# A change to a kernel

A Trainium2 kernel in raw Bass. Each change is traced through the code before it is run; then its result is given, and at the end why.

## The inputs

From the reference program:

~~~python
D_MODEL = 1024
BATCH = 1
SEQ = 256
DEPTH = 2
CTX_LEN = 256
GRID_W = 64
EPS = 1e-6
BR_WIDTH = D_MODEL // 2
N_BRANCH = 3
DA_SUB = 64
DA_VDIM = 2 * DA_SUB
DA_HEADS = BR_WIDTH // DA_VDIM
DA_QK = DA_HEADS * 2 * DA_SUB
BLOCK_Q = 128
ROPE_BASE = 10000.0
ROPE_NF = DA_SUB // 4
HY_WIDTH = BR_WIDTH
HY_SHORT = 3
HY_BANDS = 16
HY_EMB = 1 + 2 * HY_BANDS
HY_HIDDEN = 64
HY_TARGET = 1e-2
HY_FAST_DECAY = 0.3
HY_SLOW_DECAY = 1.5
HY_MIN_DECAY = math.log(HY_TARGET) / HY_SLOW_DECAY
HY_MAX_DECAY = math.log(HY_TARGET) / HY_FAST_DECAY
GM_WIDTH = BR_WIDTH
GM_GROUPS = 8
GM_CHUNK = 128
COL_K = 0
COL_V = COL_K + DA_QK
COL_Q = COL_V + BR_WIDTH
COL_GA = COL_Q + DA_QK
COL_HY = COL_GA + BR_WIDTH
COL_GB = COL_HY + 3 * HY_WIDTH
COL_GM = COL_GB + BR_WIDTH
COL_GC = COL_GM + 2 * GM_WIDTH
COL_MG = COL_GC + BR_WIDTH
COL_END = COL_MG + N_BRANCH * D_MODEL
DEPTH_2 = 1
HEAD_DIM = 64
ROPE_DIM = HEAD_DIM // 4
ROPE_THETA = 500000.0
NORM_EPS = 1e-6
ATTN_SCALE = HEAD_DIM ** -0.5
def setup_inputs(seed=0):
    out = dict(first_inputs(seed))
    for name, value in second_inputs(seed + 1).items():
        if name != "x":
            out[name + "_2"] = value
    return out
def setup_inputs(seed=0):
    import zlib
    import numpy as np
    out = dict(_drawn_inputs(seed))
    spreads = {}
    factors = {'ada_b': 2.77,
     'da_lambda': 6.628,
     'da_subln': 5.5,
     'hy_short_b': 3.892,
     'gm_ln_g': 8.0,
     'gm_ln_b': 8.0,
     'gm_bs': 3.044,
     'nsa_q_gain_2': 6.534,
     'nsa_kc_gain_2': 8.0,
     'nsa_ks_gain_2': 8.0,
     'nsa_kw_gain_2': 8.0,
     'nsa_pe_k_2': 8.0,
     'nsa_pe_v_2': 3.997,
     'moba_q_gain_2': 6.482,
     'moba_k_gain_2': 7.4,
     'g_ple_2': 3.849}
    for name, (base, spread) in spreads.items():
        noise = np.random.default_rng([zlib.crc32(name.encode()), seed]).standard_normal(out[name].shape)
        drawn = base * np.exp(spread * noise) if base else spread * noise
        out[name] = __import__('jax').numpy.asarray(drawn.astype(out[name].dtype))
    for name, factor in factors.items():
        out[name] = (out[name] * factor).astype(out[name].dtype)
    return out
~~~

## The kernel

This version passes the check below. Parts that the changes do not touch are left out, as marked.

~~~python
import math
import numpy as np
import concourse.bass as bass
from concourse import mybir
F32 = mybir.dt.float32
F32R = mybir.dt.float32r
I32 = mybir.dt.int32
ACT = mybir.ActivationFunctionType
ALU = mybir.AluOpType
AXX = mybir.AxisListType.X
P = 128
D = 1024
KT = D // P
TOK = 256
ALL = 2 * TOK
BR = 512
BT = BR // P
HEADS = 4
DEPTH = 2
EPS = 1e-6
RAW = 4
SPLIT = 4
AHEAD = 2
# ... lines 24 to 27 left out
EARLY_SEL = 10
KEPT_SEL = 6
# ... lines 30 to 35 stand in the diff
FT = D_FF // P
NCMP = 15
# ... lines 38 to 50 left out
QUAD = [(0, 0), (0, 1), (1, 0), (1, 1), (0, 2), (1, 2), (2, 0), (2, 1), (2, 2), (0, 3), (1, 3), (2, 3), (3, 0), (3, 1), (3, 2), (3, 3)] + \
# ... lines 52 to 54 left out
    for _ in range(3):
        scale = 2.0 ** (8 - math.ceil(math.log2(rest)))
        part = math.floor(rest * scale) / scale
# ... lines 58 to 67 left out
        self.t, self.kind, self.l, self.j, self.n, self.use = t, kind, l, j, n, use
def plan():
    tiles, extra, uses = [], {}, 0
    def add(kind, l, j, n, banks):
        nonlocal uses
        tiles.append(Tile(len(tiles), kind, l, j, n, uses))
        uses += banks
    def ada_part(l, g, qs):
# ... lines 76 to 78 left out
                tiles[-1].use = next(T.use for T in reversed(tiles) if T.kind == "ada" and T.j == (g, 0))
        if qs[-1] == 3:
            nonlocal uses
            extra["ada", l, g] = uses
            uses += 1
# ... lines 84 to 92 stand in the diff
        for g in range(4):
            tiles[-1 - g].use = tiles[-1].use
# ... lines 95 to 101 stand in the diff
                add(kind, l, j, n if kind == "q" else ALL, 1)
        rows("v", l, 4, ALL)
# ... lines 104 to 176 left out
    return tiles, extra
POOLED = ("x0", ("out", 0), ("out", 1), "g_ffn")
# ... lines 179 to 184 stand in the diff
        self.tiles, self.extra = plan()
        self.first = {}
        for T in self.tiles:
            self.first.setdefault((T.kind, T.l), T.t)
        self.sems, self.count, self.table, self.dry = {}, {}, {}, True
        self.memory()
        M, G = self.M, self.G
# ... lines 192 to 196 left out
    def mark(self, sem, *key):
        self.count[sem] = self.count.get(sem, 0) + 1
        if self.dry:
            assert key not in self.table, key
            self.table[key] = (sem, self.count[sem])
            return None, 1
        assert self.table[key] == (sem, self.count[sem]), key
        return self.sems[sem], 1
    def at(self, *key):
        if self.dry:
            return None, 0
        sem, value = self.table[key]
        return self.sems[sem], value
    def landing(self, name):
        if self.dry:
            assert name not in self.table
            self.table[name] = 16
            return None, 16
        return self.sems["in_" + name], 16
    def landed(self, name):
        if self.dry:
            return None, 0
        return self.sems["in_" + name], self.table[name]
    def also(self, *key):
# ... lines 221 to 231 stand in the diff
        nc, sb = self.nc, self.sb
        self.G = [nc.alloc_psum_tensor(f"gemm_bank{i}", [P, 512], F32) for i in range(4)]
        self.M = [nc.alloc_psum_tensor(f"misc_bank{i}", [P, 512], F32) for i in range(4)]
        self.raw = sb("raw", [P, RAW, 1024])
        self.whi = sb("whi", [P, SPLIT, 1024], F32R)
        self.wlo = sb("wlo", [P, SPLIT, 1024], F32R)
        self.x = sb("x", [P, KT, ALL])
        at = nc.sbuf_base
        self.hhi = sb("hhi", [P, KT, ALL], F32R)
        self.branch_out = nc.alloc_sbuf_tensor_at("branch_out", [P, KT, ALL], F32, offset=at)
        self.hlo = sb("hlo", [P, KT, ALL], F32R)
        at = nc.sbuf_base
        self.arena = sb("arena", [P, 24, ALL])
        self.arena_r = nc.alloc_sbuf_tensor_at("arena_r", [P, 24, ALL], F32R, offset=at)
        at = nc.sbuf_base
        self.y = sb("y", [P, 12, ALL])
        self.y_r = nc.alloc_sbuf_tensor_at("y_r", [P, 12, ALL], F32R, offset=at)
        self.tmp = sb("tmp", [P, 5, ALL])
        self.shared = sb("shared", [P, 2048])
        self.stat = sb("stat", [P, 40])
        self.sq_sum = sb("sq_sum", [P, ALL])
        self.hy_rs = sb("hy_rs", [P, BT])
        self.cond_w = sb("cond_w", [P, KT, 32])
# ... lines 255 to 261 stand in the diff
        self.cmp_xl = sb("cmp_xl", [P, 16, 2 * NCMP], F32R)
        self.cmp_hid = sb("cmp_hid", [P, 2, 2 * NCMP])
# ... lines 264 to 267 left out
        self.const_a = sb("const_a", [P, sum(c for _, _, c in CONST_A)])
        self.const_b = sb("const_b", [P, sum(c for _, _, c in CONST_B)])
        self.c = {}
        for whole, parts in ((self.const_0, CONST_0), (self.const_a, CONST_A), (self.const_b, CONST_B)):
            at = 0
            for name, rows, cols in parts:
                self.c[name] = whole[0:rows, at:at + cols]
                at += cols
# ... lines 276 to 282 stand in the diff
        self.dft = self.shared[:, 0:512].rearrange("p (a n) -> p a n", a=2)
# ... lines 284 to 330 left out
    def pe_bank(self, use):
        if use >= 4:
            self.pe.wait_ge(*self.at("evac", use - 4))
        return self.G[use % 4]
# ... lines 335 to 337 left out
            self.pe.wait_ge(*self.at("tile_lo", T.t))
# ... lines 339 to 347 left out
            self.pe.wait_ge(*self.at("tile_lo", T.t))
# ... lines 349 to 355 left out
    def pe_feature(self, T, bank, hi, lo, begun=None, col=0):
        at = TOK if T.kind in ("ffg", "ffu") else 0
        h_hi, h_lo = (self.mh, self.ml) if T.kind == "wout" else (self.hhi, self.hlo)
# ... lines 359 to 367 left out
    def pe_tiles(self, n):
        for _ in range(n):
            self.pe_tile(self.tiles[self.pe_next])
            self.pe_next += 1
    def pe_tile(self, T):
# ... lines 373 to 375 left out
        kind, j = T.kind, T.j
        if kind == "ada":
            pe.wait_ge(*self.raw_landed(T.t))
        else:
            pe.wait_ge(*self.at("tile_lo", T.t))
        if kind == "ada":
# ... lines 382 to 392 stand in the diff
            m = self.pe_feature(T, self.G[j % 2], hi, lo)
        elif kind in ("k", "q", "hy", "gu", "gate", "esel", "zc", "head", "wout", "wout2", "ffu", "pgate"):
# ... lines 395 to 398 left out
        elif kind in ("v", "gv", "vm", "vsg"):
# ... lines 400 to 443 left out
                pe.wait_ge(*self.at("evac", self.tiles[T.t - 1].use))
# ... lines 445 to 448 left out
        elif kind == "pproj":
            if j == 0:
                pe.wait_ge(*self.at("ple_lo"))
            for o in range(4):
                if j == 0:
                    pe.wait_ge(*self.at("down_r", 4 + o))
                for k in range(2):
                    c = slice((o * 2 + k) * P, (o * 2 + k + 1) * P)
                    t = slice(k * TOK, (k + 1) * TOK)
# ... lines 458 to 469 stand in the diff
        if T.j == 2:
            self.pe.wait_ge(*self.at("rstd", "g_ffn"))
        return self.M[T.use % 4]
    def pe_sum(self, stage, k, n, first=None, last=None):
        if stage in POOLED:
            if k == KT - 1:
                self.pe_pooled(stage, n)
            return
        first, last = k == 0 if first is None else first, k == KT - 1 if last is None else last
        self.pe.wait_ge(*self.at("sq", stage, k))
        self.pe.matmul(self.sum_bank.get(stage, self.M[0])[:, 0:n], self.c["mean_all"], self.tmp[:, k % 2, 0:n], start=first, stop=last).then_inc(*self.mark("pe_sum", "summed", stage, k))
    def pe_pooled(self, stage, n):
        bank = self.sum_bank.get(stage, self.M[0])[:, 0:n]
# ... lines 483 to 486 left out
    def hid(self, l):
        return self.tmp[0:64, 3, 0:TOK] if l else self.y[0:64, 0, 0:TOK]
    def pe_hidden(self, l, s):
        pe, c = self.pe, self.c
        hid = self.hid(l)
        if s:
            pe.wait_ge(*self.at("hid", l, 0))
        pe.matmul(self.M[1][0:64, 0:TOK], c[f"hy_w{s + 1}{l}"], hid if s else c["hy_z"], start=True, stop=True).then_inc(*self.mark("pe_filter", "hid_mm", l, s))
    def pe_taps(self, l):
        pe, hid = self.pe, self.hid(l)
        pe.wait_ge(*self.at("hid", l, 1))
        pe.wait_ge(*self.landed(f"hy_w3{l}"))
        for part in range(2):
# ... lines 500 to 508 left out
    def pe_tap_norm(self, l):
        pe, sq = self.pe, self.tap_rows(l)[1][:, 0, :]
# ... lines 511 to 523 left out
        for part in range(2):
# ... lines 525 to 528 left out
    def pe_front(self):
        pe = self.pe
# ... lines 531 to 550 stand in the diff
                pe.wait_ge(*self.at("tile_lo", T.t))
                self.pe_bank(T.use)
            if k == n:
                pe.wait_ge(*self.at("h", T.l, k))
                n += 1
# ... lines 556 to 562 stand in the diff
        self.pe.wait_ge(*self.at("sq", ("res", 0, s), k))
        self.pe.matmul(self.M[0][:, self.half(s)], self.c["mean_all"], self.tmp[:, k % 2, self.half(s)], start=(k == 0), stop=(k == KT - 1)).then_inc(*self.mark("pe_sum", "summed", ("res", 0, s), k))
    def pe_cross_queries(self, tiles):
        n = 0
        for step, (i, k) in enumerate(QUAD):
            T = tiles[i]
            if k == 0:
                self.pe.wait_ge(*self.at("tile_lo", T.t))
# ... lines 571 to 581 left out
            self.pe.wait_ge(*self.at("tile_lo", T.t))
# ... lines 583 to 615 left out
            pe.wait_ge(*self.at("evac", self.tiles[self.first[kind, l]].use + j % 4))
# ... lines 617 to 666 left out
                    pe.wait_ge(*self.at("evac", self.tiles[self.first["v", l]].use + 3))
# ... lines 668 to 793 left out
        for _ in range(count):
# ... lines 795 to 828 left out
        tiles = ((j, 6), (j, 7), (8 + j, 12 + j))
        for first, second in ((2, 0), (0, 1), (1, 2)) if i else ((0, 0), (1, 1), (2, 2)):
# ... lines 831 to 854 left out
        pe, mm, bank, n = self.pe, self.pe.matmul, self.pair_banks[p % 2][0], i + 1
# ... lines 856 to 862 left out
        for kind in range(2):
# ... lines 864 to 924 left out
        pe.wait_ge(*self.at("evac", self.tiles[self.first["vsg", 2]].use + 1))
# ... lines 926 to 964 left out
        self.pe_next = 0
# ... lines 966 to 974 left out
    def act_root(self, stage, n):
        self.act.wait_ge(*self.at("summed", stage, KT - 1))
        self.act.activation(self.tmp[:, 2, 0:n], self.sum_bank.get(stage, self.M[0])[:, 0:n], ACT.Sqrt, bias=self.c["eps"]).then_inc(*self.mark("act_root", "root", stage))
    def act_hi(self):
# ... lines 979 to 987 stand in the diff
            if split:
                self.act_hi()
            self.act_tile(self.tiles[self.act_done])
            self.act_done += 1
    def act_tile(self, T):
        act, kind, l, j, n = self.act, T.kind, T.l, T.j, T.n
        b = self.G[T.use % 4]
        if kind == "ada":
# ... lines 996 to 1005 stand in the diff
            act.activation(dst, b[:, 0:n], ACT.Copy).then_inc(*self.mark("act_evac", "evac", T.use))
        elif kind in ("v", "gv", "vm", "vsg"):
            if j == 3:
                act.wait_ge(*self.at("used", T.t))
# ... lines 1010 to 1098 left out
    def act_hidden(self, l, s):
        self.act.wait_ge(*self.at("hid_arg", l, s))
        self.act.activation(self.hid(l), self.tmp[0:64, 3, TOK:ALL], ACT.Sin).then_inc(*self.mark("act_filter", "hid", l, s))
    def act_tap_sq(self, l):
        act, (taps, sq, _) = self.act, self.tap_rows(l)
# ... lines 1104 to 1106 left out
    def act_tap_root(self, l):
        self.act.wait_ge(*self.at("tap_norm", l))
        self.act.activation(self.hy_rs[:], self.M[l][:, 0:BT], ACT.Sqrt, bias=self.c["zero"]).then_inc(*self.mark("act_filter", "tap_root", l))
    def act_kern(self, l, part):
        self.act.wait_ge(*self.at("spec_mm", l, 2 * part + 1))
        self.act.activation(self.odd[:, part, :], self.spec_bank(l, 2 * part + 1)[:, :], ACT.Copy).then_inc(*self.mark("act_filter", "kern_odd", l, part))
        if l and part == 1:
# ... lines 1114 to 1136 stand in the diff
        self.act_tiles(3)
        self.act_tap_sq(0)
# ... lines 1139 to 1141 left out
        for part in range(2):
# ... lines 1143 to 1201 left out
    def act_gmlp(self, l):
# ... lines 1203 to 1207 left out
        act.activation(roots, moments[:, :, 1], ACT.Sqrt, bias=self.c["eps"]).then_inc(*self.mark("act_gmlp", "ln_root", l))
        for t in range(ntt - 1):
            self.act_tiles(LN_FILL[l][t])
# ... lines 1211 to 1235 stand in the diff
            c = slice(s * TOK, (s + 1) * TOK)
            m = act.activation(t[:, c], self.arena[:, 12 + k, c], ACT.Identity, scale=self.modA[:, k, s:s + 1], bias=self.mods[0][:, k, s:s + 1])
        m.then_inc(*self.mark("act_h", "h_sum", 0, k))
# ... lines 1239 to 1275 left out
    def act_block1(self, l):
        act, n = self.act, TOK if l else ALL
        if l:
            self.act_tiles(1, split=False)
            self.act_tiles(4)
            for i in range(2):
                act.wait_ge(*self.at("trig_arg", i))
# ... lines 1283 to 1290 stand in the diff
            self.act_tiles(1)
        self.act_attention(l)
# ... lines 1293 to 1297 left out
        act.wait_ge(*self.at("evac", self.tiles[self.act_done - 1].use))
# ... lines 1299 to 1322 left out
    def act_cmp_turn(self, which):
        use = self.extra["turn", which]
        self.act.wait_ge(*self.at("cmp_turned", which))
        hid, to = self.G[use % 4][:, 0:4 * NCMP].rearrange("p (o n) -> p o n", o=2), self.cmp_hid[:]
        if which == "v":
            hid, to = hid.unsqueeze(2).broadcast_to([P, 2, 4, 2 * NCMP]), self.cmp_every
        self.act.activation(to, hid, ACT.Copy, scale=0.5).then_inc(*self.mark("act_evac", "evac", use))
# ... lines 1330 to 1357 left out
        act.wait_ge(*self.at("evac", self.tiles[self.act_done - 1].use))
        self.act_pair("k", 4)
        self.act_tiles(3 + 4)
        act.wait_ge(*self.at("used", self.tiles[self.act_done - 1].t))
# ... lines 1362 to 1407 left out
    def scalar_program(self):
        act, ins = self.act, self.ins
# ... lines 1410 to 1420 left out
    def own(self, ins):
        self.dve_steps += 1
        ins.then_inc(*self.mark("dve_own", "own", self.dve_steps))
        self.dve.wait_ge(*self.at("own", self.dve_steps))
    def dve_rstd(self, stage, n):
        self.dve.wait_ge(*self.at("root", stage))
        self.dve.reciprocal(self.tmp[:, 2, 0:n], self.tmp[:, 2, 0:n]).then_inc(*self.mark("dve_rstd", "rstd", stage))
        self.dve.wait_ge(*self.at("rstd", stage))
    def dve_lo(self):
# ... lines 1430 to 1436 stand in the diff
            if split:
                self.dve_lo()
            self.dve_tile(self.tiles[self.dve_done])
            self.dve_done += 1
    def dve_tile(self, T):
        dve, kind, l, j, n = self.dve, T.kind, T.l, T.j, T.n
# ... lines 1443 to 1449 left out
            dve.scalar_tensor_tensor(o3[:, :, 0:TOK - 1], b3[:, :, 1:TOK], sw[:, j, 2:3], o3[:, :, 0:TOK - 1], ALU.mult, ALU.add).then_inc(*self.mark("dve_evac", "evac", T.use))
# ... lines 1451 to 1456 left out
            dve.scalar_tensor_tensor(self.arena_r[:, slot + 4, 0:n], th, 0.5, self.arena_r[:, slot, 0:n].bitcast(F32), ALU.mult, ALU.subtract).then_inc(*self.mark("dve_evac", "evac", T.use))
            self.also("gated", l, j)
        elif kind == "sel":
            br, pair, o = j
            th, acc = self.tmp[:, T.use % 2, 0:n], self.y[:, 2 * pair + o, 0:n]
            dve.wait_ge(*self.at("sel_tanh", T.use))
            if br == 0:
                dve.scalar_tensor_tensor(acc, th, 1.0, b[:, 0:n], ALU.add, ALU.mult).then_inc(*self.mark("dve_evac", "evac", T.use))
            else:
                self.own(dve.scalar_tensor_tensor(th, th, 1.0, b[:, 0:n], ALU.add, ALU.mult))
                dve.tensor_tensor(acc, acc, th, ALU.add).then_inc(*self.mark("dve_evac", "evac", T.use))
            if br == 2 and 2 * pair + o:
                self.dve_merged(l, 2 * pair + o - 1, n)
        elif kind == "term" and l and 4 * j[0] + j[1] < KEPT_SEL:
            dve.wait_ge(*self.at("used", T.t))
            for o in range(2):
                k = 2 * j[1] + o
                acc, th, term = self.y[:, k, 0:n], self.kept(KT * j[0] + k), self.G[(T.use + o) % 4][:, 0:n]
                if j[0] == 0:
                    dve.scalar_tensor_tensor(acc, th, 1.0, term, ALU.add, ALU.mult).then_inc(*self.mark("dve_evac", "evac", T.use + o))
                else:
                    self.own(dve.scalar_tensor_tensor(th, th, 1.0, term, ALU.add, ALU.mult))
                    dve.tensor_tensor(acc, acc, th, ALU.add).then_inc(*self.mark("dve_evac", "evac", T.use + o))
# ... lines 1480 to 1491 left out
                dve.scalar_tensor_tensor(dst, self.bsel[br * 8 + k], 1.0, self.G[(T.use + o) % 4][:, 0:TOK], ALU.add, ALU.mult).then_inc(*self.mark("dve_evac", "evac", T.use + o))
# ... lines 1493 to 1498 left out
                    dve.scalar_tensor_tensor(self.hlo[:, k, 0:TOK], self.acc2[:, k, :], 0.5, self.hhi[:, k, 0:TOK].bitcast(F32), ALU.mult, ALU.subtract).then_inc(*self.mark("dve_half", "merged", 2, k))
        elif kind == "wout2":
            dve.wait_ge(*self.at("used", T.t))
            dve.tensor_tensor(self.x[:, j, 0:TOK], self.x[:, j, 0:TOK], b[:, 0:TOK], ALU.add).then_inc(*self.mark("dve_evac", "evac", T.use))
# ... lines 1503 to 1514 left out
            dve.tensor_tensor(th, th, b[:, 0:TOK], ALU.mult).then_inc(*self.mark("dve_evac", "evac", T.use))
# ... lines 1516 to 1522 left out
            dve.tensor_tensor(self.y[:, j, 0:TOK], b[:, 0:TOK], self.tmp[:, 2, 0:TOK], ALU.mult).then_inc(*self.mark("dve_evac", "evac", T.use))
# ... lines 1524 to 1527 left out
        self.dve.scalar_tensor_tensor(self.ml[:, k, 0:n], self.y[:, k, 0:n], 0.5, self.mh[:, k, 0:n].bitcast(F32), ALU.mult, ALU.subtract).then_inc(*self.mark("dve_half", "merged", l, k))
# ... lines 1529 to 1533 left out
    def dve_ffn_lo(self, f):
        th = self.tmp[:, self.tiles[self.first["ffu", 2] + 2 * f].use % 2, TOK:ALL]
        self.dve.wait_ge(*self.at("ffn_hi", f))
        self.dve.scalar_tensor_tensor(self.al[:, f, :], th, 0.5, self.ah[:, f, :].bitcast(F32), ALU.mult, ALU.subtract).then_inc(*self.mark("dve_half", "ffn_lo", f))
    def dve_half(self, gain, k, at):
# ... lines 1539 to 1548 stand in the diff
        self.own(v.tensor_scalar(k, k, MAGIC, None, ALU.add))
        self.own(v.tensor_scalar(k, k, MAGIC, None, ALU.subtract))
# ... lines 1551 to 1558 left out
    def dve_hidden(self, l, s):
        v, c = self.dve, self.c
        arg, k = self.tmp[0:64, 3, TOK:ALL], self.tmp[0:64, 4, 0:TOK]
        v.wait_ge(*self.at("hid_mm", l, s))
        self.own(v.tensor_scalar(arg, self.M[1][0:64, 0:TOK], c[f"hy_b{s + 1}{l}"], c[f"hy_freq{l}"][:, s:s + 1], ALU.add, ALU.mult))
        self.dve_sine(arg, k).then_inc(*self.mark("dve_filter", "hid_arg", l, s))
# ... lines 1565 to 1574 left out
    def dve_tap_add(self, l):
        v, sq = self.dve, self.tap_rows(l)[1]
# ... lines 1577 to 1583 left out
        v, (a, _, sd) = self.dve, self.tap_rows(l)
# ... lines 1585 to 1587 left out
    def dve_kern(self, l):
        v = self.dve
        for part, k in enumerate((self.kre, self.kim)):
# ... lines 1591 to 1595 left out
                m = v.scalar_tensor_tensor(k[:, 1, :], even, -1.0, odd, ALU.mult, ALU.add)
# ... lines 1597 to 1627 stand in the diff
        self.dve_taps(0)
# ... lines 1629 to 1708 left out
        v.wait_ge(*self.at("evac", self.tiles[self.first["hy", l] + 11].use))
# ... lines 1710 to 1758 left out
    def dve_gmlp(self, l):
        v, st, ntt, early = self.dve, self.stat, 2 if l else 4, 1 if l else 2
        moments, roots = self.ln_moments(ntt)
        for t in range(ntt):
            v.wait_ge(*self.at("evac", self.tiles[self.first["gv", l]].use + t))
            raw = st[:, (8, 32)[t % 2]:(14, 38)[t % 2]]
# ... lines 1765 to 1773 left out
        for _ in range(early):
# ... lines 1775 to 1788 left out
    def dve_lambda(self, l):
        v = self.dve
        for j in range(2):
            m = v.tensor_tensor(self.lam_t[:, j, :], self.lambdas[:, l, 2 * j, :], self.lambdas[:, l, 2 * j + 1, :], ALU.mult)
        self.own(m)
        self.own(v.tensor_reduce(self.lam_e[l][:, 0:2], self.lam_t[:], AXX, ALU.add))
        v.tensor_scalar(self.subg[l][:], self.c[f"subln{l}"], 0.2 + 0.6 * math.exp(-0.3 * l), None, ALU.mult).then_inc(*self.mark("dve_mod", "lam_sum", l))
    def both(self, name, n):
        return self.c[name].unsqueeze(2).broadcast_to([P, n, 2])
    def dve_mod(self, l):
        v, mod, b = self.dve, self.mods[l], self.both(f"ada_b{l}", 24)
# ... lines 1800 to 1839 stand in the diff
        for k in range(KT + 1):
            if k < KT:
                t = self.tmp[:, slots[k % 4], 0:TOK]
                v.scalar_tensor_tensor(t, self.x[:, k, 0:TOK], self.c[gain][:, k:k + 1], self.tmp[:, 2, 0:TOK], ALU.mult, ALU.mult).then_inc(*self.mark("dve_h", "hn_sum", gain, k))
# ... lines 1844 to 1846 left out
                v.tensor_tensor(self.hlo[:, q, 0:TOK], self.tmp[:, slots[q % 4], 0:TOK], self.hhi[:, q, 0:TOK].bitcast(F32), ALU.subtract).then_inc(*self.mark("dve_half", "hn", gain, q))
# ... lines 1848 to 1856 left out
        v.tensor_tensor(x, x, out, ALU.add).then_inc(*self.mark("dve_x", "x_new", 0, s, k))
    def dve_cross_h(self, s):
        v, c, mod = self.dve, self.half(s), self.mods[1]
        for k in range(KT + 1):
            if k < KT:
                v.scalar_tensor_tensor(self.tmp[:, (0, 1, 3, 4)[k % 4], c], self.x[:, k, c], self.modA[:, k, s:s + 1], self.tmp[:, 2, c], ALU.mult, ALU.mult).then_inc(*self.mark("dve_h", "h_sum", 1, s, k))
# ... lines 1863 to 1865 left out
                v.scalar_tensor_tensor(self.hlo[:, q, c], self.tmp[:, (0, 1, 3, 4)[q % 4], c], mod[:, q, s:s + 1], self.hhi[:, q, c].bitcast(F32), ALU.add, ALU.subtract).then_inc(*self.mark("dve_half", "h", 1, s, q))
# ... lines 1867 to 1884 left out
    def dve_block1(self, l):
        v, n = self.dve, TOK if l else ALL
        if l:
            self.dve_tiles(6, split=False)
            self.dve_tiles(2)
            self.dve_trig(0, 0)
# ... lines 1891 to 1897 stand in the diff
            self.dve_tiles(2)
        for r, (a, b) in enumerate(ROPE):
# ... lines 1900 to 2120 left out
    def pool_sums(self, stage, n):
        pool, acc = self.pool, self.sq_sum[:, 0:n]
        pool.wait_ge(*self.at("sq", stage, 0))
        for k in range(1, KT - 1):
            pool.wait_ge(*self.at("sq", stage, k))
            if k > 1:
                pool.wait_ge(*self.at("pooled", stage, k - 1))
            pool.tensor_tensor(acc, self.tmp[:, 0, 0:n] if k == 1 else acc, self.tmp[:, k % 2, 0:n], ALU.add).then_inc(*self.mark("pool_sum", "pooled", stage, k))
    def pool_filter(self, l):
        self.pool.dma_start(self.hy_w3, self.ins[f"hy_w3{l}"]).then_inc(*self.landing(f"hy_w3{l}"))
# ... lines 2131 to 2137 stand in the diff
                self.pool_filter(0)
                pool.dma_start(self.const_b[:, FILTER_COLS:], ins["const_b"][:, FILTER_COLS:]).then_inc(*self.landing("const_b"))
                pool.dma_start(self.dft, ins["dft"]).then_inc(*self.landing("dft"))
                pool.dma_start(self.idft, ins["idft"]).then_inc(*self.landing("idft"))
# ... lines 2142 to 2154 left out
        pool.dma_start(self.cv_w2, ins["cv_w2"]).then_inc(*self.landing("cv_w2"))
        pool.dma_start(self.ple, ins["ple"]).then_inc(*self.landing("ple"))
        self.pool_sums("g_ffn", TOK)
    def sync_program(self):
# ... lines 2159 to 2168 stand in the diff
        for g in range(3):
            sp.wait_ge(*self.landed(f"out{g}"))
# ... lines 2171 to 2176 left out
def program(nc, ins, out):
# ... lines 2178 to 2181 left out
    for name in list(k.count) + ["in_" + n for n in k.table if isinstance(n, str)] + [f"raw{r}" for r in range(RAW)]:
        k.sems[name] = nc.alloc_semaphore(name)
# ... lines 2184 to 2196 left out
def _layout(i):
# ... lines 2198 to 2205 left out
    def ada(l, a, b):
        tiles.append(i["ada_w"][l].reshape(4, 2, P, 6, BR).transpose(3, 0, 2, 1, 4)[a:b].reshape(-1, P, 1024))
# ... lines 2208 to 2214 stand in the diff
        hy = _columns(w[:, 2048:3584])
        if l == 0:
# ... lines 2217 to 2230 left out
        if l == 0:
            at = len(tiles)
            ada(1, 2, 4)
            both = tiles.pop(at)
# ... lines 2235 to 2242 left out
        if l == 0:
            at = len(tiles)
            ada(1, 4, 6)
            both, done = tiles.pop(at), 0
# ... lines 2247 to 2366 left out
~~~

## The check

Each version is built for the chip and then run in the instruction-level simulator with its race detector on. The run must end, and the outputs must be finite and agree with the reference within bounds. A version can fail by a data race, a semaphore race, a deadlock, NaN or inf, wrong values, a read of memory that it has not written, or a refusal by the build. The simulator fills memory that was never written with NaN and refuses most reads of bytes that still belong to an earlier tile. The race detector takes semaphore waits and drains, with what follows from them, as order. Queue order serves between TensorE's matmuls and transposes, except in the row-tile case below; on another engine it does not order a compute instruction's write after an earlier compute instruction's read, whatever the distance. It also counts as data races, when nothing orders them, two engines on one PSUM bank and 32-partition quadrant, reads included; two matmuls from different row tiles of one tiling mode into one bank and quadrant; and two Pool instructions in which different Q7 cores both read or both write the same 16 partitions, the cores being counted from each operand's start partition. A wait on an engine's compute instruction covers its earlier compute instructions. Most reads of SBUF or PSUM bytes last written under another tensor's name are refused, padding included.

## Change 1, to the kernel above

~~~diff
--- before.py
+++ after.py
@@ -30,6 +30,11 @@
 CROSS_SUMS = (18, 20, 22, 24, 25, 27, 29, 31)
 CROSS_SQ = ((0, 1, 2, 3, 4), (5,), (6, 7), ())
 CROSS_KEYS = ((0, 0), (1, 0), (2, 0), (0, 1), (1, 1), (3, 0), (2, 1), (3, 1))
+FRONT_ADA = (0, 2, 1, 3)
+ASIDE = ((0, 1), (0, 3))
+QUAD_ADA, QUAD_TURN, QUAD_HIDDEN = (2, 5, 8, 11), (7, 13), 4
+FRONT = 4 * len(FRONT_ADA)
+LANDINGS = 8
 WOUT_ADA = {0: (4, (0, 1)), 1: (4, (2, 3)), 3: (5, (0, 1)), 4: (5, (2, 3))}
 ROPE = ((0, 3), (3, 6), (6, 8))
 D_FF = 2816
@@ -84,9 +89,10 @@
     def ada(l, g):
         nonlocal uses
         for q in range(4):
-            add("ada", l, (g, q), 0, 1 if q == 3 else 0)
-        extra["ada", l, g] = uses
-        uses += 1
+            add("ada", l, (g, q), 0, 1 if q == 3 and (l, g) not in ASIDE else 0)
+        if (l, g) not in ASIDE:
+            extra["ada", l, g] = uses
+            uses += 1
     def rows(kind, l, ntt, n):
         for g in range(4):
             add(kind, l, g, n, ntt if g == 3 else 0)
@@ -95,7 +101,7 @@
     for l in range(DEPTH):
         n = ALL if l == 0 else TOK
         if l == 0:
-            for g in range(4):
+            for g in FRONT_ADA:
                 ada(0, g)
         for kind in ("q", "k") if l else ("k", "q"):
             for j in range(4):
@@ -179,6 +185,7 @@
 class Kernel:
     SLOTS = [0, 1, 2, 3, 6, 7] + list(range(8, 16))
     SPREAD = (4, 5, 10, 11, 12, 13)
+    FRONT_GROUPS = tuple((0, g) for g in FRONT_ADA)
     LATE_ADA = ((0, 4), (0, 5), (1, 0), (1, 1))
     def __init__(self, nc, ins, out):
         self.nc, self.ins, self.out = nc, ins, out
@@ -221,11 +228,20 @@
         if self.dry:
             self.table[key] = list(self.table.values())[-1]
     def raw_sem(self, t):
+        if t < FRONT:
+            return self.landing(f"ada{t}")
         return (None, 16) if self.dry else (self.sems[f"raw{t % RAW}"], 16)
     def raw_landed(self, t):
+        if t < FRONT:
+            return self.landed(f"ada{t}")
         if self.dry:
             return None, 0
-        return self.sems[f"raw{t % RAW}"], 16 * (t // RAW + 1)
+        return self.sems[f"raw{t % RAW}"], 16 * ((t - FRONT) // RAW + 1)
+    def raw_tile(self, t):
+        if t >= FRONT:
+            return self.raw[:, t % RAW, :]
+        row = (0, 2, 4, 6, 8, 10, 20, 22)[t % LANDINGS]
+        return self.arena[:, row:row + 2, :].rearrange("p a n -> p (a n)")
     def sb(self, name, shape, dt=F32):
         return self.nc.alloc_sbuf_tensor(name, shape, dt)
     def memory(self):
@@ -255,7 +271,7 @@
         self.mods = [sb(f"mod{l}", [P, 24, 2]) for l in range(DEPTH)]
         self.modA = sb("modA", [P, KT, 2])
         self.subg = [sb(f"sub_gain{l}", [P, 1]) for l in range(DEPTH)]
-        self.lam_t = self.tmp[:, 2, 0:128].rearrange("p (j d) -> p j d", j=2)
+        self.lam_t = self.y[:, 1, 0:128].rearrange("p (j d) -> p j d", j=2)
         self.lam_e = [sb(f"lam_e{l}", [P, 4]) for l in range(DEPTH)]
         self.pos = sb("pos", [P, TOK], I32)
         self.cmp_xh = sb("cmp_xh", [P, 16, 2 * NCMP], F32R)
@@ -276,7 +292,7 @@
         self.ident = self.c["ident"]
         self.cond = self.c["cond"].rearrange("p (k s) -> p k s", s=32)
         self.rope = self.c["rope"].rearrange("p (a t) -> p a t", a=2)
-        self.rows = self.c["lambda"]
+        self.late_rows, self.front_rows = self.c["lambda"], self.y[:, 2, :]
         self.lambdas = self.c["lambda"].rearrange("p (l j d) -> p l j d", l=DEPTH, j=4)
         self.sw = [self.c[f"hy_sw{l}"].rearrange("p (m j) -> p m j", j=4) for l in range(DEPTH)]
         self.cmp_add = self.c["cmp_add"].rearrange("p (i n) -> p i n", i=2)
@@ -382,11 +398,15 @@
             g, q = j
             if T.t == 0:
                 pe.wait_ge(*self.at("cond_silu"))
-            if q == 0:
+            raw, bank = self.raw_tile(T.t), self.ada_bank(T)
+            if q == 0 and (T.l, g) in ASIDE:
+                if (T.l, g) == ASIDE[1]:
+                    pe.wait_ge(*self.at("rows", *ASIDE[0]))
+            elif q == 0:
                 self.pe_bank(T.use)
             for kk in range(2):
                 c = 32 * ((2 * q + kk) % 4)
-                m = pe.matmul(self.G[T.use % 4][c:c + 32, :], self.cond_w[:, 2 * q + kk, :], self.raw[:, T.t % RAW, kk * BR:(kk + 1) * BR], start=(q < 2), stop=(q >= 2), tile_position=(0, c))
+                m = pe.matmul(bank[c:c + 32, :], self.cond_w[:, 2 * q + kk, :], raw[:, kk * BR:(kk + 1) * BR], start=(q < 2), stop=(q >= 2), tile_position=(0, c))
         elif kind == "bgate":
             if j >= 2:
                 pe.wait_ge(*self.at("evac", T.use - 2))
@@ -458,12 +478,19 @@
                     m = self.three(self.M[o][:, j * TOK:(j + 1) * TOK], hi[:, c], lo[:, c], self.ph[:, t], self.pl[:, t], k == 0, k == 1)
         m.then_inc(*self.mark("tile_used", "used", T.t))
     def pe_turn(self, l, g):
-        pe = self.pe
-        b = self.pe_bank(self.extra["ada", l, g])
+        pe, rows = self.pe, self.rows(l, g)
+        if (l, g) in ASIDE:
+            b = self.M[3]
+            if (l, g) == ASIDE[1]:
+                pe.wait_ge(*self.at("turned", *ASIDE[0]))
+        else:
+            b = self.pe_bank(self.extra["ada", l, g])
         pe.wait_ge(*self.at("rows", l, g))
         for i in range(4):
-            m = pe.transpose(b[:, i * P:(i + 1) * P], self.rows[:, i * P:(i + 1) * P], self.ident)
+            m = pe.transpose(b[:, i * P:(i + 1) * P], rows[:, i * P:(i + 1) * P], self.ident)
         m.then_inc(*self.mark("pe_turn", "ada_turn", l, g))
+    def ada_bank(self, T):
+        return self.M[2] if (T.l, T.j[0]) in ASIDE else self.G[T.use % 4]
     def pe_ff_gate(self, T):
         if T.use >= 4:
             self.pe.wait_ge(*self.at("evac", T.use - 4))
@@ -531,20 +558,16 @@
         pe.wait_ge(*self.landed("const_h"))
         self.pe_hidden(0, 0)
         self.pe_tiles(4)
-        self.pe_hidden(0, 1)
         pe.wait_ge(*self.landed("const_a"))
-        self.pe_tiles(2)
+        self.pe_tiles(1)
+        self.pe_sum("x0", KT - 1, ALL)
         self.pe_turn(0, 0)
-        self.pe_sum("x0", KT - 1, ALL)
-        self.pe_tiles(4)
-        self.pe_turn(0, 1)
-        self.pe_tiles(4)
+        self.pe_tiles(3)
         self.pe_turn(0, 2)
-        self.pe_tiles(2)
-        self.pe_turn(0, 3)
     def pe_quad(self):
-        pe, tiles, n = self.pe, self.tiles[self.pe_next:self.pe_next + 4], 0
-        for i, k in QUAD:
+        pe, n = self.pe, 0
+        tiles = self.tiles[FRONT:FRONT + 4]
+        for step, (i, k) in enumerate(QUAD):
             T = tiles[i]
             s, c = T.t % SPLIT, slice(k * P, (k + 1) * P)
             if k == 0:
@@ -556,7 +579,16 @@
             m = self.three(self.G[T.use % 4][:, 0:T.n], self.whi[:, s, c], self.wlo[:, s, c], self.hhi[:, k, 0:T.n], self.hlo[:, k, 0:T.n], k == 0, k == KT - 1)
             if k == KT - 1:
                 m.then_inc(*self.mark("tile_used", "used", T.t))
-                self.pe_next += 1
+            if step in QUAD_ADA:
+                self.pe_tiles(2)
+            elif step == QUAD_HIDDEN:
+                self.pe_hidden(0, 1)
+            elif step in QUAD_TURN:
+                self.pe_turn(*ASIDE[QUAD_TURN.index(step)])
+        assert self.pe_next == FRONT
+        self.pe_next += 4
+    def rows(self, l, g):
+        return self.front_rows if (l, g) in self.FRONT_GROUPS else self.late_rows
     def half(self, s):
         return slice(s * TOK, (s + 1) * TOK)
     def pe_cross_sum(self, s, k):
@@ -979,9 +1011,9 @@
         t, act = self.act_next, self.act
         if t < len(self.tiles) and self.tiles[t].kind != "ada":
             act.wait_ge(*self.raw_landed(t))
-            if t >= SPLIT:
+            if t >= FRONT + SPLIT:
                 act.wait_ge(*self.at("used", t - SPLIT))
-            act.activation(self.whi[:, t % SPLIT, :], self.raw[:, t % RAW, :], ACT.Copy).then_inc(*self.mark("tile_hi", "tile_hi", t))
+            act.activation(self.whi[:, t % SPLIT, :], self.raw_tile(t), ACT.Copy).then_inc(*self.mark("tile_hi", "tile_hi", t))
         self.act_next += 1
     def act_tiles(self, n, split=True):
         for _ in range(n):
@@ -996,10 +1028,18 @@
             g, q = j
             if q == 3:
                 act.wait_ge(*self.at("used", T.t))
-                if (l, g) != (0, 0):
+                if (l, g) == self.LATE_ADA[0]:
+                    act.wait_ge(*self.at("lam_sum", DEPTH - 1))
+                elif T.t >= FRONT:
                     act.wait_ge(*self.at("ada_turn", l if g else 0, g - 1 if g else 5))
-                act.activation(self.rows[:], b[:, :], ACT.Copy).then_inc(*self.mark("act_evac", "evac", T.use))
-                self.also("rows", l, g)
+                elif g != FRONT_ADA[0]:
+                    act.wait_ge(*self.at("ada_turn", 0, FRONT_ADA[FRONT_ADA.index(g) - 1]))
+                m = act.activation(self.rows(l, g), self.ada_bank(T)[:, :], ACT.Copy)
+                if (l, g) in ASIDE:
+                    m.then_inc(*self.mark("act_rows", "rows", l, g))
+                else:
+                    m.then_inc(*self.mark("act_evac", "evac", T.use))
+                    self.also("rows", l, g)
         elif kind in ("k", "q", "zc"):
             act.wait_ge(*self.at("used", T.t))
             dst = {"k": self.K, "q": self.Q}[kind][:, j, 0:n] if kind != "zc" else self.Z[:, 4 + j, :]
@@ -1114,23 +1154,18 @@
             self.also("evac", self.extra["spec", 1])
     def act_front(self):
         act = self.act
+        act.wait_ge(*self.landed("const_a"))
+        act.activation(self.stat[:, 38:39], self.c["eps"], ACT.Sqrt, bias=self.c["zero"])
         act.wait_ge(*self.landed("x"))
         act.wait_ge(*self.landed("ctx"))
         act.wait_ge(*self.at("cond_silu"))
         for k in range(KT):
-            if k == 4:
-                self.act_hidden(0, 0)
-            if k == 6:
-                act.wait_ge(*self.at("lam_sum", DEPTH - 1))
-                self.act_tiles(4, split=False)
             self.act_sq("x0", k, ALL, self.x[:, k, :]).then_inc(*self.mark("act_sq", "sq", "x0", k))
+        self.act_tiles(4, split=False)
         self.act_root("x0", ALL)
-        self.act_hidden(0, 1)
-        self.act_tiles(8, split=False)
-        for l in range(DEPTH):
-            act.activation(self.lam_e[l][:, 0:2], self.lam_e[l][:, 0:2], ACT.Exp).then_inc(*self.mark("act_mod", "lam_exp", l))
+        self.act_hidden(0, 0)
         self.act_tiles(4, split=False)
-        for _ in range(AHEAD + 16):
+        for _ in range(AHEAD + FRONT):
             self.act_hi()
     def act_first(self):
         self.act_tiles(1, split=False)
@@ -1211,25 +1246,26 @@
         if l == 0:
             self.act_tiles(1, split=False)
         self.act_tiles(LN_FILL[l][-1] - (l == 0))
-    def act_h(self, l):
+    def act_h(self):
         for k in range(KT):
-            if l == 0 and k % 2:
+            if k == KT // 2:
+                self.act_tiles(4, split=False)
+                self.act_hidden(0, 1)
+                for l in range(DEPTH):
+                    self.act.wait_ge(*self.at("lam_sum", l))
+                    self.act.activation(self.lam_e[l][:, 0:2], self.lam_e[l][:, 0:2], ACT.Exp).then_inc(*self.mark("act_mod", "lam_exp", l))
+                self.act_tiles(4, split=False)
+            if k % 2:
                 self.act_h_sum(k)
-            self.act.wait_ge(*self.at("h_sum", l, k))
+            self.act.wait_ge(*self.at("h_sum", 0, k))
             t = self.tmp[:, (0, 1, 3, 4)[k % 4], :]
-            if l == 0:
-                m = self.act.activation(self.hhi[:, k, :], t, ACT.Copy)
-            else:
-                for s in range(2):
-                    c = slice(s * TOK, (s + 1) * TOK)
-                    m = self.act.activation(self.hhi[:, k, c], t[:, c], ACT.Identity, bias=self.mods[l][:, k, s:s + 1])
-            m.then_inc(*self.mark("act_half", "h_hi", l, k))
-            if l == 0 and k in (1, 2):
+            self.act.activation(self.hhi[:, k, :], t, ACT.Copy).then_inc(*self.mark("act_half", "h_hi", 0, k))
+            if k in (1, 2):
                 self.act_hi()
     def act_h_sum(self, k):
         act, t = self.act, self.tmp[:, (0, 1, 3, 4)[k % 4], :]
         act.wait_ge(*self.at("normed", k))
-        act.wait_ge(*self.at("mod", 0))
+        act.wait_ge(*self.at("mod" if k >= KT // 2 else "mod_begun", 0))
         if k >= 4:
             act.wait_ge(*self.at("h", 0, k - 4))
         for s in range(2):
@@ -1283,8 +1319,8 @@
                 act.activation((self.cos, self.sin)[i], self.tmp[:, 3, 0:TOK], ACT.Sin).then_inc(*self.mark("act_filter", "trig", i))
                 self.act_tiles(1 if i else 2)
         else:
-            act.wait_ge(*self.at("mod", l))
-            self.act_h(l)
+            act.wait_ge(*self.at("mod_begun", 0))
+            self.act_h()
             self.act_first()
             self.act_tiles(4)
         if l == 0:
@@ -1430,7 +1466,7 @@
         t, dve = self.dve_next, self.dve
         if t < len(self.tiles) and self.tiles[t].kind != "ada":
             dve.wait_ge(*self.at("tile_hi", t))
-            dve.tensor_tensor(self.wlo[:, t % SPLIT, :], self.raw[:, t % RAW, :], self.whi[:, t % SPLIT, :].bitcast(F32), ALU.subtract).then_inc(*self.mark("tile_lo", "tile_lo", t))
+            dve.tensor_tensor(self.wlo[:, t % SPLIT, :], self.raw_tile(t), self.whi[:, t % SPLIT, :].bitcast(F32), ALU.subtract).then_inc(*self.mark("tile_lo", "tile_lo", t))
         self.dve_next += 1
     def dve_tiles(self, n, split=True):
         for _ in range(n):
@@ -1539,10 +1575,15 @@
         self.dve.wait_ge(*self.at("hn_hi", gain, k))
         self.dve.scalar_tensor_tensor(self.hlo[:, k, at:at + TOK], self.x[:, k, 0:TOK], self.c[gain][:, k:k + 1], self.hhi[:, k, at:at + TOK].bitcast(F32), ALU.mult, ALU.subtract).then_inc(*self.mark("dve_half", "hn", gain, k))
     def dve_turned(self, l, g):
-        use = self.extra["ada", l, g]
+        aside = (l, g) in ASIDE
+        bank = self.M[3] if aside else self.G[self.extra["ada", l, g] % 4]
         self.dve.wait_ge(*self.at("ada_turn", l, g))
-        strips = self.G[use % 4][:, :].rearrange("p (m q s) -> p m s q", m=4, q=4)[:, :, 0:2, :]
-        self.dve.tensor_reduce(self.mods[l][:, 4 * g:4 * g + 4, :], strips, AXX, ALU.add).then_inc(*self.mark("dve_evac", "evac", use))
+        strips = bank[:, :].rearrange("p (m q s) -> p m s q", m=4, q=4)[:, :, 0:2, :]
+        m = self.dve.tensor_reduce(self.mods[l][:, 4 * g:4 * g + 4, :], strips, AXX, ALU.add)
+        if aside:
+            m.then_inc(*self.mark("dve_turned", "turned", l, g))
+        else:
+            m.then_inc(*self.mark("dve_evac", "evac", self.extra["ada", l, g]))
     def dve_turns(self, arg, k, stage, shift=0.0):
         v = self.dve
         self.own(v.tensor_scalar(k, arg, 1.0 / (TWO_PI * stage), shift / TWO_PI, ALU.mult, ALU.add))
@@ -1597,31 +1638,37 @@
             else:
                 m = v.tensor_tensor(k[:, 1, :], even, odd, ALU.subtract)
             m.then_inc(*self.mark("dve_filter", "kern", l, part))
+    def dve_sums(self, stage, n):
+        v, acc = self.dve, self.sq_sum[:, 0:n]
+        v.wait_ge(*self.at("sq", stage, 0))
+        for k in range(1, KT - 1):
+            v.wait_ge(*self.at("sq", stage, k))
+            if k > 1:
+                v.wait_ge(*self.at("pooled", stage, k - 1))
+            v.tensor_tensor(acc, self.tmp[:, 0, 0:n] if k == 1 else acc, self.tmp[:, k % 2, 0:n], ALU.add).then_inc(*self.mark("dve_sum", "pooled", stage, k))
+    def dve_normed(self, a, b):
+        for k in range(a, b):
+            self.dve.tensor_tensor(self.arena[:, 12 + k, :], self.x[:, k, :], self.tmp[:, 2, :], ALU.mult).then_inc(*self.mark("dve_x", "normed", k))
     def dve_front(self):
         v = self.dve
         self.dve_hidden(0, 0)
-        v.wait_ge(*self.landed("const_a"))
-        for l in range(DEPTH):
-            self.dve_lambda(l)
-        self.dve_hidden(0, 1)
+        self.dve_sums("x0", ALL)
         self.dve_turned(0, 0)
         self.dve_rstd("x0", ALL)
-        self.dve_turned(0, 1)
         v.wait_ge(*self.landed("x"))
         v.wait_ge(*self.landed("ctx"))
-        for k in range(KT):
-            v.tensor_tensor(self.arena[:, 12 + k, :], self.x[:, k, :], self.tmp[:, 2, :], ALU.mult).then_inc(*self.mark("dve_x", "normed", k))
+        self.dve_normed(0, 2)
+        self.dve_tiles(FRONT, split=False)
         self.dve_turned(0, 2)
+        self.dve_mod_half(0)
+        self.dve_next = FRONT
+    def dve_lambdas(self):
+        v = self.dve
         for l in range(DEPTH):
             v.wait_ge(*self.at("lam_exp", l))
             e = self.lam_e[l]
             self.own(v.tensor_tensor(e[:, 2:3], e[:, 1:2], e[:, 0:1], ALU.subtract))
             v.tensor_scalar(e[:, 3:4], e[:, 2:3], -(0.8 - 0.6 * math.exp(-0.3 * l)), None, ALU.add).then_inc(*self.mark("dve_mod", "lam", l))
-        self.dve_tiles(16, split=False)
-        self.dve_turned(0, 3)
-        self.dve_mod(0)
-        for _ in range(1 + 16):
-            self.dve_lo()
     def dve_first(self):
         self.dve_tiles(2, split=False)
         self.dve_tiles(1)
@@ -1800,40 +1847,62 @@
         v.wait_ge(*self.at("evac", self.extra["ada", l, 3]))
         self.own(v.tensor_tensor(mod[:, 0:16, :], mod[:, 0:16, :], b[:, 0:16, :], ALU.add))
         v.scalar_tensor_tensor(self.modA[:], mod[:, 8:16, :], 1.0, self.both(f"norm_pre{l}", 8), ALU.add, ALU.mult).then_inc(*self.mark("dve_mod", "mod", l))
+    def dve_mod_half(self, part):
+        v, mod = self.dve, self.mods[0]
+        half = slice(4 * part, 4 * part + 4)
+        shift_scale = mod[:, 0:16, :].rearrange("p (a k) s -> p a k s", a=2)[:, :, half, :]
+        bias = self.c["ada_b0"][:, 0:16].rearrange("p (a k) -> p a k", a=2)[:, :, half].unsqueeze(3).broadcast_to([P, 2, 4, 2])
+        for g in (part, 2 + part):
+            v.wait_ge(*(self.at("turned", 0, g) if (0, g) in ASIDE else self.at("evac", self.extra["ada", 0, g])))
+        self.own(v.tensor_tensor(shift_scale, shift_scale, bias, ALU.add))
+        gain = self.both("norm_pre0", 8)[:, half, :]
+        v.scalar_tensor_tensor(self.modA[:, half, :], mod[:, 8 + 4 * part:12 + 4 * part, :], 1.0, gain, ALU.add, ALU.mult).then_inc(*self.mark("dve_mod", "mod" if part else "mod_begun", 0))
     def dve_mod_gate(self, l):
         v, mod, b = self.dve, self.mods[l], self.both(f"ada_b{l}", 24)
         v.wait_ge(*self.at("evac", self.extra["ada", l, 5]))
         self.own(v.tensor_tensor(mod[:, 16:24, :], mod[:, 16:24, :], b[:, 16:24, :], ALU.add))
         v.tensor_tensor(mod[:, 16:24, :], mod[:, 16:24, :], self.both(f"norm_post{l}", 8), ALU.mult).then_inc(*self.mark("dve_mod", "mod_gate", l))
-    def dve_h(self, l):
-        v, mod, A = self.dve, self.mods[l], self.modA
-        v.wait_ge(*self.at("mod", l))
-        if l == 0:
-            v.wait_ge(*self.at("normed", KT - 1))
-        slots = (0, 1, 3, 4)
-        for k in range(KT + 1):
-            if k < KT and (l or k % 2 == 0):
-                t = self.tmp[:, slots[k % 4], :]
-                for s in range(2):
-                    c = slice(s * TOK, (s + 1) * TOK)
-                    if l == 0:
-                        m = v.tensor_scalar(t[:, c], self.arena[:, 12 + k, c], A[:, k, s:s + 1], mod[:, k, s:s + 1], ALU.mult, ALU.add)
-                    else:
-                        m = v.scalar_tensor_tensor(t[:, c], self.x[:, k, c], A[:, k, s:s + 1], self.tmp[:, 2, c], ALU.mult, ALU.mult)
-                m.then_inc(*self.mark("dve_h", "h_sum", l, k))
-            if k:
-                q = k - 1
-                t = self.tmp[:, slots[q % 4], :]
-                v.wait_ge(*self.at("h_hi", l, q))
-                if l == 0:
-                    m = v.tensor_tensor(self.hlo[:, q, :], t, self.hhi[:, q, :].bitcast(F32), ALU.subtract)
-                else:
-                    for s in range(2):
-                        c = slice(s * TOK, (s + 1) * TOK)
-                        m = v.scalar_tensor_tensor(self.hlo[:, q, c], t[:, c], mod[:, q, s:s + 1], self.hhi[:, q, c].bitcast(F32), ALU.add, ALU.subtract)
-                m.then_inc(*self.mark("dve_half", "h", l, q))
-                if l == 0 and q in (1, 2, 3):
-                    self.dve_lo()
+    def dve_h_sum(self, k):
+        v, mod, A, t = self.dve, self.mods[0], self.modA, self.tmp[:, (0, 1, 3, 4)[k % 4], :]
+        v.wait_ge(*self.at("mod" if k >= KT // 2 else "mod_begun", 0))
+        v.wait_ge(*self.at("normed", k))
+        for s in range(2):
+            c = slice(s * TOK, (s + 1) * TOK)
+            m = v.tensor_scalar(t[:, c], self.arena[:, 12 + k, c], A[:, k, s:s + 1], mod[:, k, s:s + 1], ALU.mult, ALU.add)
+        m.then_inc(*self.mark("dve_h", "h_sum", 0, k))
+    def dve_h_lo(self, k):
+        v = self.dve
+        v.wait_ge(*self.at("h_hi", 0, k))
+        v.tensor_tensor(self.hlo[:, k, :], self.tmp[:, (0, 1, 3, 4)[k % 4], :], self.hhi[:, k, :].bitcast(F32), ALU.subtract).then_inc(*self.mark("dve_half", "h", 0, k))
+    def dve_h(self):
+        v = self.dve
+        self.dve_h_sum(0)
+        self.dve_lo()
+        self.dve_h_lo(0)
+        self.dve_normed(2, 3)
+        self.dve_h_sum(2)
+        self.dve_h_lo(1)
+        self.dve_lo()
+        self.dve_normed(3, 4)
+        self.dve_h_lo(2)
+        self.dve_lo()
+        self.dve_h_lo(3)
+        self.dve_lo()
+        self.dve_normed(4, 8)
+        self.dve_hidden(0, 1)
+        v.wait_ge(*self.landed("const_a"))
+        for l in range(DEPTH):
+            self.dve_lambda(l)
+        self.dve_turned(0, 1)
+        self.dve_turned(0, 3)
+        self.dve_mod_half(1)
+        self.dve_h_sum(4)
+        self.dve_h_lo(4)
+        v.wait_ge(*self.at("hid", 0, 1))
+        self.dve_h_sum(6)
+        for k in range(5, KT):
+            self.dve_h_lo(k)
+        self.dve_lambdas()
     def dve_hn(self, gain):
         v, slots = self.dve, (0, 1, 3, 4)
         self.dve_rstd({"g_mix": ("res", 1)}.get(gain, gain), TOK)
@@ -1891,7 +1960,7 @@
             self.dve_tiles(1)
             self.dve_trig(0, 1)
         else:
-            self.dve_h(l)
+            self.dve_h()
             self.dve_first()
             self.dve_tiles(2)
             self.dve_kern(0)
@@ -2131,7 +2200,6 @@
         self.pool.dma_start(self.decay, self.ins["hy_decay"]).then_inc(*self.landing(f"hy_decay{l}"))
     def gpsimd_program(self):
         pool, ins = self.pool, self.ins
-        self.pool_sums("x0", ALL)
         for l in range(DEPTH):
             if l == 0:
                 pool.wait_ge(*self.at("mod", 0))
@@ -2159,10 +2227,13 @@
         sp = self.sp
         sp.dma_start(self.x[:, :, 0:TOK], self.ins["x"]).then_inc(*self.landing("x"))
         sp.dma_start(self.x[:, :, TOK:ALL], self.ins["ctx"]).then_inc(*self.landing("ctx"))
-        for T in self.tiles:
-            if T.t >= RAW:
-                sp.wait_ge(*self.at("used" if self.tiles[T.t - RAW].kind == "ada" else "tile_lo", T.t - RAW))
-            sp.dma_start(self.raw[:, T.t % RAW, :], self.ins["stream"][T.t]).then_inc(*self.raw_sem(T.t))
+        first, second = FRONT - LANDINGS, FRONT + RAW
+        for t in [*range(first), *range(FRONT, second), *range(first, FRONT), *range(second, len(self.tiles))]:
+            if first <= t < FRONT:
+                sp.wait_ge(*self.at("used", t - LANDINGS))
+            elif t >= second:
+                sp.wait_ge(*self.at("used" if self.tiles[t - RAW].kind == "ada" else "tile_lo", t - RAW))
+            sp.dma_start(self.raw_tile(t), self.ins["stream"][t]).then_inc(*self.raw_sem(t))
         for g, (a, b) in enumerate(((0, 4), (4, 7), (7, 8))):
             sp.wait_ge(*self.at("out", b - 1))
             sp.dma_start(self.out[:, a:b, :], self.x[:, a:b, 0:TOK]).then_inc(*self.landing(f"out{g}"))
@@ -2208,7 +2279,8 @@
     for l in range(DEPTH):
         w = i["w_in"][l]
         if l == 0:
-            ada(0, 0, 4)
+            for g in FRONT_ADA:
+                ada(0, g, g + 1)
         for c in (1024, 0) if l else (0, 1024):
             tiles.append(_columns(w[:, c:c + 512]))
         tiles.append(_rows(w[:, 512:1024]))
~~~

### Trace

1. Hunks in order.
   - Constants FRONT_ADA, ASIDE, QUAD_ADA/TURN, FRONT=16, LANDINGS=8.
   - `ada()`: ASIDE groups take no G bank uses; group order is 0,2,1,3.
   - `raw_sem/raw_landed/raw_tile`: tiles 0..15 get their own semaphores and land in arena rows 0-11 and 20-23; tile 16 onward uses the raw ring.
   - `lam_t` goes to y row 1, the front rows to y row 2, the late rows stay in `c["lambda"]`.
   - PE: ASIDE groups use M[2] (gemv) and M[3] (turn); `pe_front` is shortened; `pe_quad` interleaves ada tiles, the second hidden layer and turns.
   - ACT: `act_hi` threshold, evacuation of rows, a dummy Sqrt into stat column 38, `act_front` and `act_h` reordered.
   - DVE: `dve_turned`, `dve_sums` (taken from Pool), `dve_normed`, `dve_front`, `dve_mod_half`, `dve_h` split up.
   - Pool loses `pool_sums("x0")`; the SP issue order changes; the host layout follows FRONT_ADA.

2. Bank uses. g0 has use 0 and turn 1; g2 has 2 and 3; g1 and g3 advance nothing. Quad tiles 16..19 get uses 4..7, waiting on evac 0..3. Those are marked by ACT rows(0,0), `dve_turned(0,0)`, ACT rows(0,2) and `dve_turned(0,2)`. Every key exists.

3. Tile stream. SP issues 0..7, 16..19, then 8..15 with `used` t-8, then 20 onward. Tile 8 reuses rows 0-1 after `used` 0. Ring values: tile 16 gives 16*((0)//4+1)=16, tile 20 gives 32, agreeing with one DMA per slot. Tile 20 waits `tile_lo` 16, which itself waited `tile_hi` 16, so both readers are covered. Host order and plan order both follow FRONT_ADA.

4. Does an arena landing overlap `normed`? Normed rows are 12..19; landings are 0..11 and 20..23. Disjoint. Q/K evacuation into the arena comes after `used` 16 at the earliest. PE issues the last ada tile after step 11, ahead of tile 16's last step, and matmuls finish in program order, so the wait covers tile 15's reads. The landing bytes are written and read under `arena`.

5. Squares. `dve_sums` follows `dve_hidden(0,0)`, whose hid_mm needs only PE's first matmul. `acc` in place is guarded by `pooled` k-1. PE's pooled sum uses the same key; the waits in `act_sq` and `pe_pooled` are left out, but they look up the key and not the engine. ACT then evacuates tiles 0..3, before `act_root`; PE reaches tile 3 before `pe_sum`, so no cycle.

6. PE front: tiles 0-3, tile 4, `pe_sum`, turn(0,0), tiles 5-7, turn(0,2). ACT's second `act_tiles(4)` waits used 7 and ada_turn(0,0), both ahead of turn(0,2). `pe_next` is 8; the quad adds 4x2, so `assert self.pe_next == FRONT` holds.

7. Splits. ACT: AHEAD+FRONT=18 calls cover tiles 16, 17, and k=1,2 cover 18, 19. DVE starts at `dve_next = FRONT` with four `dve_lo`. Step 0 (0,0) needs lo 16 and h0; step 2 (1,0) lo 17; step 6 (2,0) lo 18; step 12 (3,0) lo 19. Each is produced without mod's second half.

8. Could the quad deadlock? Tiles 8-11 run after steps 2 and 5. ACT at k=4 waits used 11 and writes rows(0,1), which PE awaits at step 7. hid_mm(0,1) comes after step 4, which needs h2. DVE reaches `dve_hidden(0,1)` after h_lo(3), which needs only ACT k=3. ACT's `act_hidden(0,1)` then waits hid_arg, next lam_sum, both earlier on DVE than `dve_turned(0,3)`. Tiles 12-15 follow steps 8 and 11 and need h3, already made. Turn(0,3) at step 13 waits turned(0,1) and rows(0,3). DVE then makes mod and h4. No cycle.

9. Scratch tmp rows. `dve_hidden(0,1)` writes tmp[3] TOK:ALL: the earlier readers are ACT h_hi(2) and DVE h_lo(2). hid_mm follows PE's wait on h2 at step 4, so both are done. Row 4, last read by h_lo(3), is written only after `own` on the arg instruction; that wait covers earlier DVE work. h_sum(6) rewrites row 3 after `wait_ge("hid", 0, 1)`. ACT h_sum(7) rewrites row 4 after `mod` and h3. First hidden: h_sum(2) on row 3 against ACT's `act_hidden(0,0)` read? rows(0,2) is later on ACT, then turn(0,2), then mod_begun, so it is ordered.

10. tmp rows 0 and 1. h_sum(0) follows `root`, which follows summed and pooled. ACT h_sum(1) follows the summed wait. h_sum(4) on row 0: h_lo(0) is covered by the `own` waits and ACT's read by h_hi(0).

11. M banks. M[2]: g3's first matmul waits rows(0,1). M[3]: turn(0,3) waits turned(0,1). Later users include the taps: `pe_taps` waits hy_w30, loaded by Pool after `mod` 0, which follows turned(0,3) and rows(0,3). M[1]: the second hidden matmul waits hid(0,0), which follows DVE's read. The ada matmuls differ in column tile only, row position 0; starts at q<2 touch four separate quadrants.

12. Rows buffers. y row 2 is rewritten after the previous turn in order 0,2,1,3. Group (0,4) waits lam_sum before overwriting `c["lambda"]`; lam_sum's instruction follows the reads. `lam_t` reuse between layers sits behind `own`. The hidden vector has y row 0, lam_t row 1, front rows row 2. Whether an unprinted early writer touches y rows 1-2 is not visible; Pool's loads wait `mod`.

13. `dve_mod_half(0)` reads ada_b0 without its own const_a wait. `dve_rstd` waits `root`, and ACT waited const_a first. The bias AP is [P,2,4,2] with three free dims, the depth `tensor_reduce` already uses in `dve_turned`. Part 0 takes indices 0:4 and 8:12, groups 0 and 2, which it awaits; part 1 takes 4:8 and 12:16, groups 1 and 3. ACT's bias reads at k=1,3 stay outside part 1's bytes. Values match the old `dve_mod`.

14. Dummy Sqrt: writes stat column 38; the printed statistics use 8:14 and 32:38. `eps` and `zero` being inside const_a is not printed, but the old `act_root` had only const_a behind its visible waits. lam_exp now waits lam_sum for each layer; `dve_lambdas` waits lam_exp.

15. Weighing: no fault was found on the printed lines. The riskiest access is the hidden layer's scratch in tmp rows 3 and 4 in the middle of `dve_h`, closed by the hid_mm wait after h2 and by `own`. What remains are unseen uses of y, the arena and stat, and the semaphore total with about 20 more names. The forecast is a pass.

Verdict before the run: it passes the check (chance of passing: 80 in 100).

### Result

The version passed the check. It also gave the right result on a Trainium2 chip.

## Why change 1 passed

A near version deadlocked:

~~~text
DeadlockException: Deadlock detected!
simulate(): machine quiescent with 9 timeline(s) still parked — deadlock:
  Core 0: DVE waits for ACT, ACT waits for PE, PE waits for DVE.
  Core 0: DVE is stuck at I-11868 (TensorTensor, kernel.py:1469): tile_hi (Sem116) is 0 and must be >= 1. ACT I-9495 (Activation, kernel.py:1016) would add 1, but ACT is stuck at it; 315 more instructions would add to it.
  Core 0: ACT is stuck at I-9495 (Activation, kernel.py:1016): tile_used (Sem101) is 8 and must be >= 13. PE I-111 (Matmult, kernel.py:409) would add 1, but comes 12 instructions after I-96, where PE is stuck; 355 more instructions would add to it.
[cut]
~~~

From that version to this one:

~~~diff
--- before.py
+++ after.py
@@ -1012,5 +1012,5 @@
         if t < len(self.tiles) and self.tiles[t].kind != "ada":
             act.wait_ge(*self.raw_landed(t))
-            if t >= SPLIT:
+            if t >= FRONT + SPLIT:
                 act.wait_ge(*self.at("used", t - SPLIT))
             act.activation(self.whi[:, t % SPLIT, :], self.raw_tile(t), ACT.Copy).then_inc(*self.mark("tile_hi", "tile_hi", t))
~~~

The easiest place to break is the weight split for the first ordinary tiles, 16 to 19. `whi` has SPLIT = 4 slots, so `act_hi` waits `used` t-4 before overwriting one. For tile 16 that is `used` 12, an ada tile that the new `pe_quad` runs only after step 8, while quad step 0 already waits `tile_lo` 16.

`if t >= FRONT + SPLIT:` puts the threshold at 20 and cuts that loop. Dropping the wait is safe: ada tiles are skipped by `act_hi` and never fill `whi`, so tiles 16..19 are first users of slots 0..3. Tile 20 waits `used` 16.

The near version kept `t >= SPLIT`. Its message gives the loop: ACT stuck with `tile_used` 8, needing 13. Eight counts are tiles 0..7; no quad tile ends before tile 12, so 13 is tile 12. DVE waits `tile_hi` >= 1, the split of tile 16. PE's wait is cut from the message; it is likely `tile_lo` 16, before tiles 8 to 12.

The rule comes from the code's program order and the message: a wait must not need an increment that its own engine chain puts later. The chip run also gave the right result.

The trace in hindsight. The forecast was right. Steps 7 and 8 decided it, but neither tested the `used` t-4 wait in `act_hi`: step 1 named its threshold and step 8 ended "No cycle" without asking what tile 16 waits for. That gap is the near version's fault. The weighing named the tmp scratch as riskiest instead.

Two false steps. The first is step 8, "Tiles 12-15 follow steps 8 and 11 and need h3"; tiles 12 and 13 follow step 8, which is (2,2), so they need only h2, and h3 enters at step 9. The second is step 14, "the old `act_root` had only const_a behind its visible waits": its `summed` wait also had `pe.wait_ge(*self.landed("const_h"))` in `pe_front` behind it, so those waits alone do not place `eps` and `zero` in const_a.

Steps 5, 12, 14 and 15 rested partly on left-out lines (`act_sq`, early users of y, `eps` and `zero`, the semaphore total). The result settles those doubts for this version.

To carry over. When early stream tiles are moved behind later ones on TensorE, recheck each slot-reuse wait of the form "tile t minus slots" for the first tiles that use the slots: the tile waited for may now run after the waiter's own consumer, and may never have used the slot.
